# A change to a kernel

A Trainium2 kernel in raw Bass. Each change is traced through the code before it is run; then its result is given, and at the end why.

## The inputs

From the reference program:

~~~python
D_MODEL = 1024
BATCH = 1
SEQ = 256
DEPTH = 2
POOL_WINDOWS = (2, 4, 8, 16)
POOL_WIDTH = 512
POOL_GROUP = POOL_WIDTH // len(POOL_WINDOWS)
N_HEADS = 8
HEAD_DIM = 64
ATTN_WIDTH = N_HEADS * HEAD_DIM
MOBA_BLOCK = 256
MOBA_TOP_K = 3
Q_CHUNK = 64
ROPE_THETA = 10000.0
N_BRANCH = 2
IN_WIDTH = POOL_WIDTH + 3 * ATTN_WIDTH + N_BRANCH * D_MODEL
D_FF = 2816
EPS = 1e-6
NEG = -1e30
GRID_W = 64
NA_HEADS = 8
NA_HEAD_DIM = 64
NA_WIN_ROWS = 8
NA_WIN_COLS = 16
NA_W = NA_HEADS * NA_HEAD_DIM
RET_HEADS = 4
RET_QK_DIM = 128
RET_V_DIM = 256
RET_CHUNK = 128
RET_QK_W = RET_HEADS * RET_QK_DIM
RET_V_W = RET_HEADS * RET_V_DIM
ROPE_BASE = 10000.0
IN_SIZES = (NA_W, NA_W, NA_W, RET_QK_W, RET_QK_W, RET_V_W, RET_V_W, D_MODEL, D_MODEL)
IN_SPLITS = tuple(int(s) for s in np.cumsum(IN_SIZES)[:-1])
D_IN = int(sum(IN_SIZES))
CONV_W = 3
PLE_DIM = 256
LN_EPS = 1e-5
GN_EPS = 1e-6
DEEPNORM_ALPHA = (2.0 * DEPTH) ** 0.25
DEEPNORM_BETA = (8.0 * DEPTH) ** -0.25
def setup_inputs(seed=0):
    out = dict(first_inputs(seed))
    for name, value in second_inputs(seed + 1).items():
        if name != "x":
            out[name + "_2"] = value
    return out
def setup_inputs(seed=0):
    import zlib
    import numpy as np
    out = dict(_drawn_inputs(seed))
    spreads = {}
    factors = {'q_norm': 4.513,
     'k_norm': 4.336,
     'na_rpb_2': 59.161,
     'ret_decay_f_2': 24.512,
     'ret_decay_b_2': 24.624,
     'w_branch_a_2': 2.713,
     'conv_b_2': 8.0}
    for name, (base, spread) in spreads.items():
        noise = np.random.default_rng([zlib.crc32(name.encode()), seed]).standard_normal(out[name].shape)
        drawn = base * np.exp(spread * noise) if base else spread * noise
        out[name] = __import__('jax').numpy.asarray(drawn.astype(out[name].dtype))
    for name, factor in factors.items():
        out[name] = (out[name] * factor).astype(out[name].dtype)
    return out
~~~

## The kernel

This version passes the check below. Parts that the changes do not touch are left out, as marked.

~~~python
from contextlib import ExitStack
import numpy as np
import concourse.bass as bass
from concourse import mybir
F32 = mybir.dt.float32
F32R = mybir.dt.float32r
ACT = mybir.ActivationFunctionType
ALU = mybir.AluOpType
P = 128
T = 256
D = 1024
DT = D // P
TT = T // P
DEPTH = 2
# ... lines 15 to 17 left out
HALVES = HEADS // 2
WINDOWS = (2, 4, 8, 16)
POOL_EDGE = max(WINDOWS)
# ... lines 21 to 26 left out
ALPHA = (2.0 * DEPTH) ** 0.25
# ... lines 28 to 35 left out
MIX1 = 24
MIX2 = 42
# ... lines 38 to 44 stand in the diff
C_G1, C_B1, C_G2, C_B2, C_TAP, C_CONVB = 0, 8, 16, 24, 32, 32 + 3 * FT
C_LF = C_CONVB + FT
C_LB = C_LF + RET_HEADS
COLS2 = C_LB + RET_HEADS
K_IDENT, K_MEAN, K_HEAD = 0, P, 2 * P
# ... lines 50 to 57 left out
    def __init__(self, sem, hybrid, second=0, setup=0, between=0):
        self.sem = sem
        self.per = (hybrid, second)
        self.before = (setup, setup + DEPTH * hybrid + between)
class Place:
    def __init__(self, kind, layer):
        self.kind, self.layer = kind, layer
    def at(self, signal, n):
        return self.layer * signal.per[self.kind] + (signal.before[self.kind] + n)
# ... lines 67 to 69 left out
    for n, (kind, i) in enumerate((("A", 0), ("B", 0), ("A", 1), ("B", 1), ("D", 0))):
        step(kind, i, c0 + n, 0)
    with eng.Fori(0, PAIRS - 3) as turn:
        for n, (kind, lag) in enumerate((("A", 0), ("B", 0), ("D", 1))):
            step(kind, turn + (2 - lag), c0 + 5 + n, turn)
    for n, (kind, lag) in enumerate((("A", 0), ("B", 0), ("D", 1))):
        step(kind, PAIRS - 1 - lag, c0 + FFN_CHUNKS - 4 + n, 0)
    step("D", PAIRS - 1, c0 + FFN_CHUNKS - 1, 0)
def hybrid_and_neighbourhood_kernel(nc, xT, stream, cols1, cols2, pool_w, pT, rpb, consts, out):
    ctx = ExitStack()
    with ctx:
        def sb(name, shape, dt=F32):
            return ctx.enter_context(nc.sbuf_tensor(name, shape, dt))
        def sem(name):
            return ctx.enter_context(nc.semaphore(name))
        def signal(name, hybrid, second=0, setup=0, between=0):
            return Signal(sem(name), hybrid, second, setup, between)
# ... lines 87 to 90 left out
        in_parts = sb("in_parts", [P, 2, DT, T], F32R)
        in_hi, in_lo = in_parts[:, 0, :, :], in_parts[:, 1, :, :]
        att_hi = sb("att_hi", [P, HALVES, T], F32R)
        att_lo = sb("att_lo", [P, HALVES, T], F32R)
        br_parts = sb("br_parts", [P, 2, DT, T], F32R)
        br_hi, br_lo = br_parts[:, 0, :, :], br_parts[:, 1, :, :]
        hid_hi = sb("hid_hi", [P, 2, T], F32R)
        hid_lo = sb("hid_lo", [P, 2, T], F32R)
        ple_hi = sb("ple_hi", [P, 2, T], F32R)
        ple_lo = sb("ple_lo", [P, 2, T], F32R)
# ... lines 101 to 108 stand in the diff
        floor = sb("floor", [P, TT])
        k_floor = sb("k_floor", [P, TT])
        factor = sb("factor", [P, T])
        qk_var = sb("qk_var", [P, TT, 2 * HEADS])
        qk_rs = sb("qk_rs", [P, TT, 2 * HEADS])
        k_cols = sb("k_cols", [P, TT, 2 * P])
        stat = sb("stat", [P, 2, 8])
        group = sb("group", [P, 2, TT, 12])
        soft = sb("soft", [P, 2, TT, T])
        softT = sb("softT", [P, 2, TT, T])
# ... lines 119 to 125 left out
        area5 = sb("area5", [P, DT, T])
        work = area0
# ... lines 128 to 139 left out
        pool_both = area5[:, 0:4, :].rearrange("p a t -> p (a t)")
        pool_cur = area5[:, 4:6, :].rearrange("p a t -> p (a t)")
# ... lines 142 to 146 left out
        ple_out = area3
        ple_gate = area1
# ... lines 149 to 155 stand in the diff
        up_two = ctx.enter_context(nc.psum_tensor("up_two", [P, 2, 2, T], F32))
        banks += [gate_two[:, 0, :, :], gate_two[:, 1, :, :], up_two[:, 0, :, :], up_two[:, 1, :, :]]
# ... lines 158 to 169 left out
        mean_of = konst[:, K_MEAN:K_MEAN + P]
# ... lines 171 to 175 left out
        earlier = konst[:, K_DIST + TT * T:K_DIST + 2 * TT * T]
# ... lines 177 to 189 left out
        small_set = sem("small_set")
# ... lines 191 to 219 left out
        acc_done = signal("acc_done", 2 * (HALVES - 1), HALVES - 1)
# ... lines 221 to 246 left out
        merged_lo = signal("merged_lo", 4, 4)
# ... lines 248 to 277 left out
        ret_ready = signal("ret_ready", 0, RET_HEADS)
        ple_split_hi = signal("ple_split_hi", 0, 1)
# ... lines 280 to 290 stand in the diff
        ln_rstd = signal("ln_rstd", 0, 2)
        ln_scaled = signal("ln_scaled", 0, 2 * DT)
# ... lines 293 to 318 left out
        def _(pool):
            pool.memset(softT[:, 0, 0, :], 0.0).then_inc(warm_set, 1)
            pool.memset(eps6, EPS).then_inc(small_set, 1)
            pool.memset(eps5, LN_EPS).then_inc(small_set, 1)
            pool.memset(minus_half, -0.5).then_inc(small_set, 1)
# ... lines 324 to 329 stand in the diff
                                          if len(base.shape) > 2 else minus_half.broadcast_to([P, TT]), ALU.pow)
            def rest(out, whole, upper):
                return pool.tensor_tensor(out, whole, upper.bitcast(F32), ALU.subtract)
# ... lines 333 to 339 stand in the diff
                here = Place(0, layer)
                norm(here, 0)
# ... lines 342 to 351 left out
                for k in range(len(WINDOWS)):
# ... lines 353 to 356 left out
                    pool.tensor_tensor(sums[k % 2][:, k:4, back:T], src[:, k:4, back:T], src[:, k:4, 0:T - back],
                                       ALU.add).then_inc(pool_step.sem, 1)
# ... lines 359 to 361 left out
                for b in range(2):
                    first = sums[b][:, b:4:2, 0:POOL_EDGE]
                    pool.tensor_tensor(first, first, edge[:, b:4:2, :], ALU.mult).then_inc(pool_step.sem, 1)
                pool.wait_ge(pool_step.sem, here.at(pool_step, 10))
                for g in range(len(WINDOWS)):
                    pool.tensor_tensor(sums[g % 2][:, g, :], sums[g % 2][:, g, :],
                                       small[:, 3 + g:4 + g].broadcast_to([P, T]), ALU.mult).then_inc(pool_step.sem, 1)
# ... lines 369 to 373 left out
            def load_tables(l, n):
# ... lines 375 to 380 left out
                pool.tensor_tensor(rows, rows, masks, ALU.add).then_inc(bias_ready.sem, 1)
            pool.wait_ge(pool_y.sem, DEPTH)
            load_tables(0, 1)
            for layer in range(DEPTH):
# ... lines 385 to 388 left out
                for h in range(RET_HEADS):
                    pool.tensor_tensor(decays[:, h, :], later, cur[:, C_LF + h:C_LF + h + 1].broadcast_to([P, TT * T]),
                                       ALU.mult).then_inc(dist_step.sem, 1)
                    pool.tensor_tensor(backward[:, h, :], earlier, cur[:, C_LB + h:C_LB + h + 1].broadcast_to([P, TT * T]),
                                       ALU.mult).then_inc(dist_step.sem, 1)
# ... lines 394 to 408 left out
                rest(ple_lo[:, :, :], ple_in[:, :, :], ple_hi[:, :, :]).then_inc(ple_split.sem, 1)
# ... lines 410 to 416 left out
        def _(act):
# ... lines 418 to 420 left out
            def chunk_done(here, c, turn=0):
                act.wait_ge(w_used[c % SLOTS], here.uses(c, turn) + 1)
            def split_after(here, c, turn=0):
                split_hi(c % SLOTS, here.uses(c, turn) + 1)
# ... lines 425 to 484 left out
            def turn_halves(here, n, two):
# ... lines 486 to 488 left out
                for at in range(0, P, half):
                    other = at + half if at // half % 2 == 0 else at - half
                    act.dma_start(place[at:at + half], two[other:other + half]).then_inc(qk_turned[n % 2].sem, 16)
# ... lines 492 to 511 left out
            act.wait_ge(small_set, SMALL)
# ... lines 513 to 520 left out
            for layer in range(DEPTH):
# ... lines 522 to 527 left out
                for m in range(MIX1):
# ... lines 529 to 531 left out
                    if m < 4:
# ... lines 533 to 537 left out
                        act.activation(qk_sq[:, m % 2, :], flat(bank[:, :, :]), ACT.Square).then_inc(qk_sq_ready.sem, 1)
# ... lines 539 to 610 left out
            for layer in range(DEPTH):
# ... lines 612 to 617 left out
                def shifted_upper(n, col_b):
                    for k in range(DT):
                        act.wait_ge(ln_scaled.sem, here.at(ln_scaled, DT * n + k + 1))
                        act.activation(br_hi[:, k, :], work[:, k, :], ACT.Identity,
                                       bias=cur[:, col_b + k:col_b + k + 1]).then_inc(xs_hi.sem, 1)
                def shifted(n, col_b):
                    for k in range(DT):
# ... lines 625 to 637 stand in the diff
                        act.wait_ge(x_new.sem, here.at(x_new, 0))
                    bank = banks[4 + m % 2 if m < 38 else m - 34]
# ... lines 640 to 645 left out
                    elif m < 10:
                        two = ret_qk[:, 2 * (m - 6):2 * (m - 5), :]
                        act.activation(two, bank[:, :, :], ACT.Copy).then_inc(mix_evac.sem, 1)
# ... lines 649 to 682 left out
                    if 0 <= m - 18 < RET_HEADS:
                        h = m - 18
                        split_after(here, m)
# ... lines 686 to 688 left out
                    if m == 24:
                        act.wait_ge(ple_in_sem, (layer + 1) * 16)
                        act.activation(ple_hi[:, :, :], ple_in[:, :, :], ACT.Copy).then_inc(ple_split_hi.sem, 1)
                    if 28 <= m < 31:
                        split_after(here, m)
                        merged_upper(here, merged2, br_hi, m - 28)
# ... lines 695 to 703 stand in the diff
                            e = act.activation(ple_out[:, 2 * a:2 * a + 2, :], banks[4 + a][:, :, :], ACT.Copy)
                        e.then_inc(mix_evac.sem, 1)
                        variance(0)
                        shifted_upper(0, C_B1)
                    elif m == 37:
                        split_after(here, m)
# ... lines 710 to 712 left out
                        shifted(0, C_B1)
                    elif not 0 <= m - 18 < RET_HEADS:
                        split_after(here, m)
                def step(kind, i, c, turn):
# ... lines 717 to 719 left out
                    if kind == "A":
                        lower_half(up_gate, gate_two).then_inc(gate_part.sem, 1)
                        act.wait_ge(gate_sum.sem, here.at(gate_sum, i + 1))
                        for a in range(2):
                            mid = cur[:, bass.ds(i * 2 + (C_TAP + FT + a), 1)]
                            add = cur[:, bass.ds(i * 2 + (C_CONVB + a), 1)]
                            e = act.activation(glu_a[:, a, :], up_gate[:, a, :], ACT.Identity, bias=add, scale=mid)
                        e.then_inc(gate_act.sem, 1)
                    if kind == "B":
# ... lines 729 to 736 left out
                        for a in range(2):
                            mid = cur[:, bass.ds(i * 2 + (C_TAP + FT + FT // 2 + a), 1)]
                            add = cur[:, bass.ds(i * 2 + (C_CONVB + FT // 2 + a), 1)]
# ... lines 740 to 745 left out
                        if c == CHUNKS[1] - 3:
                            if layer < DEPTH - 1:
                                split_after(here, c, turn)
# ... lines 749 to 753 left out
                    elif c == CHUNKS[1] - 2:
                        if layer < DEPTH - 1:
                            chunk_done(here, c, turn)
                            split_after(here, c, turn)
# ... lines 758 to 764 stand in the diff
                shifted(1, C_B2)
        @block.vector
        def _(dve):
            def split_lo(s, uses):
                dve.wait_ge(hi_ready[s], uses + 1)
                dve.tensor_tensor(w_lo[:, s, :], raw[:, s, :], w_hi[:, s, :].bitcast(F32), ALU.subtract
                                  ).then_inc(lo_ready[s], 1)
            def chunk_done(here, c, turn=0):
                dve.wait_ge(w_used[c % SLOTS], here.uses(c, turn) + 1)
            def split_after(here, c, turn=0):
                split_lo(c % SLOTS, here.uses(c, turn) + 1)
# ... lines 776 to 783 left out
            def sum_squares(here, n):
                first = squares_of[n][:, 0:2, :]
                for j in range(1, HALVES):
# ... lines 787 to 789 left out
                    dve.tensor_tensor(first, first, squares_of[n][:, 2 * j:2 * j + 2, :], ALU.add).then_inc(sq_sum.sem, 1)
            def norm_factor(here, n):
                dve.wait_ge(rstd_ready.sem, here.at(rstd_ready, n + 1))
                dve.tensor_copy(factor[:, :], rstd_norms[n]).then_inc(factor_ready.sem, 1)
                dve.wait_ge(factor_ready.sem, here.at(factor_ready, n + 1))
            def merged_lower(here, j, merged, upper, lower):
                dve.wait_ge(merged_hi.sem, here.at(merged_hi, j + 1))
                rest(lower[:, 2 * j:2 * j + 2, :], merged[:, 2 * j:2 * j + 2, :], upper[:, 2 * j:2 * j + 2, :]
                     ).then_inc(merged_lo.sem, 1)
# ... lines 799 to 804 left out
            def ffn(here, c0, f, n_next, next_gains):
                final = c0 + FFN_CHUNKS - 1
                def scaled_gate(i):
                    dve.wait_ge(gate_sum.sem, here.at(gate_sum, i + (f * PAIRS + 1)))
                    dve.tensor_tensor(glu_a, glu_a, factors, ALU.mult).then_inc(gate_scaled.sem, 1)
                def scaled_up(i):
                    dve.wait_ge(up_sum.sem, here.at(up_sum, i + (f * PAIRS + 1)))
                    dve.tensor_tensor(glu_b, glu_b, factors, ALU.mult).then_inc(up_scaled.sem, 1)
                def product(i):
                    dve.wait_ge(up_scaled.sem, here.at(up_scaled, i + (f * PAIRS + 1)))
                    dve.wait_ge(gate_act.sem, here.at(gate_act, i + (f * PAIRS + 1)))
                    dve.tensor_tensor(hidden, glu_a, glu_b, ALU.mult).then_inc(prod_ready.sem, 1)
                def step(kind, i, c, turn):
# ... lines 818 to 846 left out
                    elif c == final:
                        for j in range(HALVES):
                            if j < HALVES - 1:
                                dve.wait_ge(acc_done.sem, here.at(acc_done, f * (HALVES - 1) + j + 1))
                            else:
                                chunk_done(here, c)
                            two = x[:, 2 * j:2 * j + 2, :]
                            dve.scalar_tensor_tensor(out=two, in0=banks[j][:, :, :], scalar=0.5, in1=two, op0=ALU.mult,
                                                     op1=ALU.add).then_inc(x_ready.sem, 1)
# ... lines 856 to 889 left out
            def turn_pairs(here, n, two, cos, sin):
# ... lines 891 to 893 left out
                dve.tensor_tensor(turned, turned, table(sin), ALU.mult).then_inc(qk_sin.sem, 1)
                dve.tensor_tensor(two, two, table(cos), ALU.mult).then_inc(qk_cos.sem, 1)
                dve.wait_ge(qk_sin.sem, here.at(qk_sin, n + 1))
                dve.wait_ge(qk_cos.sem, here.at(qk_cos, n + 1))
                dve.tensor_tensor(two, two, turned, ALU.add).then_inc(qk_ready.sem, 1)
# ... lines 899 to 912 left out
            for layer in range(DEPTH):
# ... lines 914 to 916 left out
                for m in range(MIX1):
# ... lines 918 to 926 left out
                    if 6 <= m < 16:
                        branch, j = (m - 8) // HALVES, (m - 8) % HALVES
                        out = u[:, 2 * (m - 6):2 * (m - 5), :] if m < 8 else gates1[branch][:, 2 * j:2 * j + 2, :]
                        dve.tensor_tensor(out, banks[4 + m % 2][:, :, :], factors, ALU.mult).then_inc(mix_scaled.sem, 1)
# ... lines 931 to 935 left out
                    if 3 <= m < 7:
                        p = m - 3
                        two = qk[:, 2 * p:2 * p + 2, :]
                        turn_pairs(here, p, two, K_COS1, K_SIN1)
                        if p >= 2:
                            dve.wait_ge(qk_ready.sem, here.at(qk_ready, p + 1))
                            dve.wait_ge(k_spread.sem, here.at(k_spread, p - 1))
                            dve.tensor_tensor(two, two, banks[p][:, :, :], ALU.mult).then_inc(k_normed.sem, 1)
# ... lines 944 to 980 left out
                    if m >= 20:
                        j = m - 20
                        two = x[:, 2 * j:2 * j + 2, :]
                        dve.tensor_tensor(two, two, banks[j][:, :, :], ALU.add).then_inc(x_ready.sem, 1)
# ... lines 985 to 996 left out
            dve.tensor_tensor(last[:, :, 0:RET_HEADS], steps[3][:, :, 0:RET_HEADS], steps[2][:, :, 0:RET_HEADS],
                              ALU.subtract).then_inc(decay_step, 1)
            dve.tensor_tensor(last[:, :, RET_HEADS:], steps[2][:, :, RET_HEADS:], steps[3][:, :, RET_HEADS:],
                              ALU.subtract).then_inc(decay_step, 1)
            dve.wait_ge(decay_step, 3)
            for layer in range(DEPTH):
# ... lines 1003 to 1020 stand in the diff
                        dve.scalar_tensor_tensor(out=br_lo[:, k, :], in0=work[:, k, :],
                                                 scalar=cur[:, col_b + k:col_b + k + 1],
                                                 in1=br_hi[:, k, :].bitcast(F32), op0=ALU.add, op1=ALU.subtract
# ... lines 1024 to 1029 stand in the diff
                        if lower and k >= 3:
                            shifted_lower(k - 3)
                    if lower:
                        for k in range(DT - 3, DT):
                            shifted_lower(k)
                for m in range(MIX2):
                    chunk_done(here, m)
# ... lines 1037 to 1054 left out
                    if 0 <= m - 18 < RET_HEADS:
# ... lines 1056 to 1058 left out
                        dve.tensor_tensor(gated, gated, banks[6][:, :, :], ALU.mult).then_inc(ret_y.sem, 1)
# ... lines 1060 to 1088 left out
                    if 28 <= m < 32:
# ... lines 1090 to 1093 left out
                        dve.tensor_tensor(part, part, banks[j % 2][:, :, :], ALU.mult).then_inc(branch_evac.sem, 1)
                        dve.wait_ge(branch_evac.sem, here.at(branch_evac, 3 + j))
                        dve.tensor_tensor(merged2[:, f:f + 2, :], merged2[:, f:f + 2, :], part, ALU.add
                                          ).then_inc(merged_ready.sem, 1)
                        if j >= 1:
# ... lines 1099 to 1110 stand in the diff
                        dve.wait_ge(mix_evac.sem, here.at(mix_evac, 29 + j))
                        dve.tensor_tensor(flat(two), flat(two), ple_gate[:, j % 2, :], ALU.mult).then_inc(ple_mul.sem, 1)
                        dve.wait_ge(ple_mul.sem, here.at(ple_mul, j + 1))
                        dve.scalar_tensor_tensor(out=x[:, 2 * j:2 * j + 2, :], in0=x[:, 2 * j:2 * j + 2, :], scalar=ALPHA,
                                                 in1=two, op0=ALU.mult, op1=ALU.add).then_inc(base_ready.sem, 1)
                    if m >= 8 and m % 2 == 0 and (m - 8) // 2 < HALVES:
                        attention_lower(here, (m - 8) // 2)
# ... lines 1118 to 1128 stand in the diff
                    for a in range(2):
                        w = cur[:, bass.ds(i * 2 + (first + a), 1)]
                        e = dve.scalar_tensor_tensor(out=out[:, a, 1:T], in0=bank[:, a, 0:T - 1], scalar=w,
                                                     in1=out[:, a, 1:T], op0=ALU.mult, op1=ALU.add)
                    e.then_inc(left.sem, 1)
                    dve.wait_ge(left.sem, here.at(left, n))
                    for a in range(2):
                        w = cur[:, bass.ds(i * 2 + (first + 2 * FT + a), 1)]
# ... lines 1137 to 1139 left out
                def step(kind, i, c, turn):
# ... lines 1141 to 1149 left out
                    if kind == "B":
# ... lines 1151 to 1163 left out
                        dve.tensor_tensor(hidden, glu_a, glu_b, ALU.mult).then_inc(prod_ready.sem, 1)
# ... lines 1165 to 1169 left out
                        hidden_lower(here, i + 1)
                    if c < CHUNKS[1] - 3 or c == CHUNKS[1] - 3 and layer < DEPTH - 1:
# ... lines 1172 to 1188 stand in the diff
                layer_norm(1, C_G2, C_B2, layer < DEPTH - 1)
        @block.tensor
        def _(pe):
            def take(here, c, turn=0):
                pe.wait_ge(lo_ready[c % SLOTS], here.uses(c, turn) + 1)
            def product(out, whi, wlo, xhi, xlo, start, stop):
                pe.matmul(out, whi, xlo, start=start, stop=False, skip_group_check=True)
                pe.matmul(out, wlo, xhi, start=False, stop=False, skip_group_check=True)
                return pe.matmul(out, whi, xhi, start=False, stop=stop, skip_group_check=True)
            def features(c, outs, hi, lo, tiles, k_first=None, fresh=True, stop=True, tile_done=None):
                s, width = c % SLOTS, len(outs) * P
                def one(f, k):
                    at = k * width + f * P
                    return product(outs[f], w_hi[:, s, at:at + P], w_lo[:, s, at:at + P], hi[:, k, :], lo[:, k, :],
                                   start=fresh and k == 0 and f % 2 == 0, stop=stop and k == tiles - 1)
                if k_first is not None:
                    for k in range(tiles):
                        k_first(k)
                        for f in range(len(outs)):
                            e = one(f, k)
                else:
                    for f in range(len(outs)):
                        for k in range(tiles):
                            e = one(f, k)
                        if tile_done and f < len(outs) - 1:
                            tile_done(f, e)
                return e.then_inc(w_used[s], 1)
            def halves(c, pair, parts, k_first=lambda k: None):
                s = c % SLOTS
                for k in range(DT):
                    k_first(k)
                    for f in range(2):
                        at = k * 2 * P + f * P
                        pe.matmul(pair[:, f, :, :], w_hi[:, s, at:at + P], parts[:, :, k, :], start=k == 0, stop=False,
                                  skip_group_check=True)
# ... lines 1224 to 1226 left out
            def two(bank):
# ... lines 1228 to 1237 left out
            def square_mean(here, n):
# ... lines 1239 to 1241 left out
                for a in range(TT):
                    for f in range(2):
                        e = pe.matmul(means[n][:, a:a + 1], squares_of[n][:, f, a * P:(a + 1) * P], mean_of[:, 0:1],
                                      start=f == 0, stop=f == 1, skip_group_check=True)
                e.then_inc(ss_ready.sem, 1)
            def spread(out, cols):
                for a in range(TT):
                    e = pe.matmul(out[:, a * P:(a + 1) * P], cols(a), ident, start=True, stop=True, skip_group_check=True)
# ... lines 1250 to 1255 stand in the diff
                    for k in range(2):
                        at = k * D + t * P
                        e = product(acc[t], w_hi[:, s, at:at + P], w_lo[:, s, at:at + P], att_hi[:, k, :],
# ... lines 1259 to 1264 stand in the diff
                        take(here, c, turn)
                    if kind == "D":
# ... lines 1267 to 1269 left out
                        else:
                            features(c, acc, hid_hi, hid_lo, 2, fresh=c == c0 + 4, stop=False)
# ... lines 1272 to 1303 left out
            def weigh_values(here, j, keys):
# ... lines 1305 to 1308 left out
                for k in range(TT):
                    n = P * sum(k * P < keys[a] for a in range(TT))
                    for half in range(2):
                        rows = slice(HEAD_DIM * half, HEAD_DIM * (half + 1))
                        h = 2 * j + half
                        e = pe.matmul(banks[7][rows, j % 2, T - n:T], v_tok[:, k, h * HEAD_DIM:(h + 1) * HEAD_DIM],
                                      flat(softT[:, half, :, :])[:, at:at + n], start=k == 0, stop=k == TT - 1,
                                      skip_group_check=True)
# ... lines 1317 to 1322 left out
            for layer in range(DEPTH):
# ... lines 1324 to 1328 left out
                def norm_start(n, c0):
# ... lines 1330 to 1340 left out
                    def start(c):
                        k_first = unscaled(n) if c == c0 else spread_at if c == c0 + 2 else None
                        if layer == 0 and n == 0 and c < 2:
                            k_first = first_pieces(c)
# ... lines 1345 to 1358 left out
                for m in range(MIX1):
# ... lines 1360 to 1377 left out
                    elif 16 <= m < 20:
                        at = (0, 2, 4, 2)[m - 16]
                        outs = two(banks[at]) + two(banks[at + 1])
                        hi, lo = (in_hi, in_lo) if m < 18 else (att_hi, att_lo)
                        features(c, outs, hi, lo, HALVES, tile_done=second_half if m == 19 else None)
                    elif m == 20:
                        features(c, two(banks[m - 20]), in_hi, in_lo, DT, k_first=lambda k: pe.wait_ge(
                            merged_lo.sem, here.at(merged_lo, k // 2 + 1)))
# ... lines 1386 to 1406 left out
                    if m == 10:
                        pe.wait_ge(pool_d.sem, here.at(pool_d, 4))
                        pe.wait_ge(pool_w_ready.sem, here.at(pool_w_ready, 1))
                        for g in range(4):
                            e = pe.matmul(banks[g // 2][:, g % 2, :], pool_cur[:, g * P:(g + 1) * P], sums[g % 2][:, g, :],
                                          start=True, stop=True, skip_group_check=True)
# ... lines 1413 to 1418 left out
                        pe.wait_ge(k_normed.sem, here.at(k_normed, 2))
                        scores(here, (m - 7) // 2, CAUSAL_KEYS)
# ... lines 1421 to 1440 stand in the diff
                    spread_factor(rstd_ln).then_inc(ln_rstd.sem, 1)
                def settled(n):
# ... lines 1443 to 1447 left out
                for m in range(MIX2):
# ... lines 1449 to 1468 left out
                    if m == 0:
                        features(m, two(bank), br_hi, br_lo, DT, k_first=settled(-1))
                    elif m in (4, 5) or 10 <= m < 14:
                        tokens(m, bank, br_hi, br_lo)
                    elif m in (22, 23):
# ... lines 1474 to 1476 left out
                        features(m, two(banks[at]) + two(banks[at + 1]), att_hi, att_lo, HALVES)
                    elif 28 <= m < 32:
# ... lines 1479 to 1492 stand in the diff
                    elif m == 38:
                        features(m, two(bank), br_hi, br_lo, DT, k_first=settled(0))
                    else:
                        features(m, two(bank), br_hi, br_lo, DT)
# ... lines 1497 to 1512 left out
                    if 0 <= m - 16 < RET_HEADS:
# ... lines 1514 to 1517 left out
                        for a in range(TT):
                            for k in range(TT):
                                e = pe.matmul(banks[h % 2][:, a, :], softT[:, h % 2, k, a * P:(a + 1) * P],
                                              ret_v[:, k, h * RET_V:(h + 1) * RET_V], start=k == 0, stop=k == TT - 1,
                                              skip_group_check=True)
# ... lines 1523 to 1532 left out
                def up_start(c):
                    if c < MIX2 + 2:
                        pe.wait_ge(mix_evac.sem, here.at(mix_evac, 30 if c == MIX2 else 32))
# ... lines 1536 to 1542 stand in the diff
def _constants():
    f32 = np.float32
# ... lines 1545 to 1582 left out
        at = i * T + (D_FF if kind == "B" else 0)
# ... lines 1584 to 1588 left out
def _columns(w, n, first=0):
# ... lines 1590 to 1654 left out
~~~

## The check

Each version is built for the chip and then run in the instruction-level simulator with its race detector on. The run must end, and the outputs must be finite and agree with the reference within bounds. A version can fail by a data race, a semaphore race, a deadlock, NaN or inf, wrong values, a read of memory that it has not written, or a refusal by the build. The simulator fills memory that was never written with NaN and refuses most reads of bytes that still belong to an earlier tile.

## Change 1, to the kernel above

~~~diff
--- before.py
+++ after.py
@@ -38,7 +38,7 @@
 CHUNKS = (2 * FFN_CHUNKS + MIX1, MIX2 + FFN_CHUNKS)
 USES = tuple(c // SLOTS for c in CHUNKS)
 STREAM = DEPTH * sum(CHUNKS)
-SMALL = 4 + len(WINDOWS)
+SMALL = 5 + len(WINDOWS)
 C_FFN1, C_MIX, C_FFN2, C_GATE, C_SCALE, C_Q, C_K = 0, 8, 16, 24, 40, 44, 45
 COLS1 = 46
 FT = 2 * D_FF // P
@@ -101,8 +101,9 @@
         konst = sb("konst", [P, CONSTS])
         col1 = sb("col1", [P, DEPTH + 1, COLS1])
         col2 = sb("col2", [P, DEPTH, COLS2])
-        small = sb("small", [P, 8])
+        small = sb("small", [P, 9])
         eps6, eps5, minus_half, floor0 = small[:, 0:1], small[:, 1:2], small[:, 2:3], small[:, 7:8]
+        minus_part = small[:, 8:9]
         decay = sb("decay", [P, 4, DEPTH * 2 * RET_HEADS])
         ms = sb("ms", [P, TT])
         rs = sb("rs", [P, TT])
@@ -149,7 +150,8 @@
         up_other = area1[:, 0, :].rearrange("p (a t) -> p a t", a=2)
         turned_places = ((softT[:, 0, :, :], softT[:, 1, :, :]), (ret_turn, ret_turn2[:, :, :]))
         backward = area3[:, :, :].rearrange("p (h m) t -> p h (m t)", h=RET_HEADS)
-        z_pairs = area5[:, 0:2, :]
+        c_sums = area5[:, 0:2, :]
+        offset_sq = factor
         decays = area5[:, :, :].rearrange("p (h m) t -> p h (m t)", h=RET_HEADS)
         banks = [ctx.enter_context(nc.psum_tensor(f"bank{b}", [P, 2, T], F32)) for b in range(4)]
         gate_two = ctx.enter_context(nc.psum_tensor("gate_two", [P, 2, 2, T], F32))
@@ -280,11 +282,19 @@
         ple_split = signal("ple_split", 0, 1)
         ple_mul = signal("ple_mul", 0, 4)
         base_ready = signal("base_ready", 0, 4)
-        z_ready = signal("z_ready", 0, 2 * HALVES)
-        z_sum = signal("z_sum", 0, 4)
-        mu_ready = signal("mu_ready", 0, 2)
+        first_done = signal("first_done", 0, 1)
+        z_ready = signal("z_ready", 0, 4)
+        shift_ready = signal("shift_ready", 0, 2)
+        x_shifted = signal("x_shifted", 0, 2 * (HALVES - 1))
         c_ready = signal("c_ready", 0, 2 * HALVES)
         c_sq = signal("c_sq", 0, 2 * HALVES)
+        c_sum1 = signal("c_sum1", 0, 2)
+        c_sum2 = signal("c_sum2", 0, 2)
+        csq_sum1 = signal("csq_sum1", 0, 2)
+        csq_sum2 = signal("csq_sum2", 0, 4)
+        offset_ready = signal("offset_ready", 0, 2)
+        offset_squared = signal("offset_squared", 0, 2)
+        centred = signal("centred", 0, 2 * HALVES)
         var_ready = signal("var_ready", 0, 2)
         ln_var = signal("ln_var", 0, 2)
         ln_rs = signal("ln_rs", 0, 2)
@@ -324,6 +334,7 @@
             for g, w in enumerate(WINDOWS):
                 pool.memset(small[:, 3 + g:4 + g], 1.0 / w).then_inc(small_set, 1)
             pool.memset(floor0, HEAD_DIM * EPS * EPS).then_inc(small_set, 1)
+            pool.memset(minus_part, -1.0 / P).then_inc(small_set, 1)
             pool.wait_ge(small_set, SMALL)
             def power(out, base):
                 return pool.tensor_tensor(out, base, minus_half.unsqueeze(1).broadcast_to([P, *base.shape[1:]])
@@ -333,7 +344,13 @@
             def norm(here, n):
                 pool.wait_ge(ms_ready.sem, here.at(ms_ready, n + 1))
                 power(rs[:, :], ms[:, :]).then_inc(rs_ready.sem, 1)
+            def first_sums(here, n):
+                pool.wait_ge(c_ready.sem, here.at(c_ready, HALVES * n + 2))
+                pool.tensor_tensor(c_sums, x[:, 0:2, :], x[:, 2:4, :], ALU.add).then_inc(c_sum1.sem, 1)
+                pool.wait_ge(c_sq.sem, here.at(c_sq, HALVES * n + 2))
+                pool.tensor_tensor(work[:, 0:2, :], work[:, 0:2, :], work[:, 2:4, :], ALU.add).then_inc(csq_sum1.sem, 1)
             def layer_norm(here, n):
+                first_sums(here, n)
                 pool.wait_ge(ln_var.sem, here.at(ln_var, n + 1))
                 power(rs[:, :], ms[:, :]).then_inc(ln_rs.sem, 1)
             for layer in range(DEPTH):
@@ -625,13 +642,16 @@
                         act.wait_ge(ln_scaled.sem, here.at(ln_scaled, DT * n + k + 1))
                         act.activation(x[:, k, :], work[:, k, :], ACT.Identity, bias=cur[:, col_b + k:col_b + k + 1]
                                        ).then_inc(x_new.sem, 1)
-                def centred_squares(n):
+                def shifted_squares(n, pairs):
                     if n == 1:
                         act.wait_ge(x_new.sem, here.at(x_new, DT))
-                    for j in range(HALVES):
+                    for j in pairs:
                         act.wait_ge(c_ready.sem, here.at(c_ready, HALVES * n + j + 1))
                         act.activation(work[:, 2 * j:2 * j + 2, :], x[:, 2 * j:2 * j + 2, :], ACT.Square
                                        ).then_inc(c_sq.sem, 1)
+                def offset_square(n):
+                    act.wait_ge(offset_ready.sem, here.at(offset_ready, n + 1))
+                    act.activation(offset_sq[:, :], banks[6][:, 1, :], ACT.Square).then_inc(offset_squared.sem, 1)
                 for m in range(MIX2):
                     chunk_done(here, m)
                     if m == 0 and layer:
@@ -695,9 +715,16 @@
                     elif m == 31:
                         merged_upper(here, merged2, br_hi, m - 28)
                         split_after(here, m)
-                    elif m == 35:
+                    elif m == 33:
                         split_after(here, m)
-                        centred_squares(0)
+                        shifted_squares(0, (0, 1))
+                    elif m in (34, 35):
+                        if m == 34:
+                            split_after(here, m)
+                        shifted_squares(0, (m - 32,))
+                        if m == 35:
+                            split_after(here, m)
+                            offset_square(0)
                     elif m == 36:
                         split_after(here, m)
                         for a in range(2):
@@ -758,7 +785,8 @@
                     elif not final:
                         split_after(here, c, turn)
                 ffn_walk(act, MIX2, step)
-                centred_squares(1)
+                shifted_squares(1, range(HALVES))
+                offset_square(1)
                 variance(1)
                 if layer < DEPTH - 1:
                     shifted_upper(1, C_B2)
@@ -1003,18 +1031,48 @@
                 here = Place(1, layer)
                 cur = col2[:, layer, :]
                 split_lo(2, here.uses(2))
-                def centred(n):
-                    dve.wait_ge(mu_ready.sem, here.at(mu_ready, n + 1))
-                    mu = banks[6][:, 0:1, :].broadcast_to([P, 2, T])
+                away = banks[6][:, 0:1, :].broadcast_to([P, 2, T])
+                def first_tile(n, k):
+                    if n == 0:
+                        e = dve.scalar_tensor_tensor(out=x[:, k, :], in0=x[:, k, :], scalar=ALPHA, in1=banks[0][:, k, :],
+                                                     op0=ALU.mult, op1=ALU.add)
+                    else:
+                        e = dve.tensor_tensor(x[:, k, :], x[:, k, :], banks[0][:, k, :], ALU.add)
+                    e.then_inc(z_ready.sem, 1)
+                def first_shifted(n):
+                    dve.wait_ge(shift_ready.sem, here.at(shift_ready, n + 1))
+                    dve.wait_ge(z_ready.sem, here.at(z_ready, 2 * n + 2))
+                    dve.tensor_tensor(x[:, 0:2, :], x[:, 0:2, :], away, ALU.add).then_inc(c_ready.sem, 1)
+                def input_shifted(n, j):
+                    two = x[:, 2 * j:2 * j + 2, :]
+                    if n == 0:
+                        e = dve.scalar_tensor_tensor(out=two, in0=two, scalar=ALPHA, in1=away, op0=ALU.mult, op1=ALU.add)
+                    else:
+                        e = dve.tensor_tensor(two, two, away, ALU.add)
+                    e.then_inc(x_shifted.sem, 1)
+                def pair_shifted(n, j):
+                    two = x[:, 2 * j:2 * j + 2, :]
+                    dve.wait_ge(x_shifted.sem, here.at(x_shifted, (HALVES - 1) * n + j))
+                    dve.tensor_tensor(two, two, banks[j][:, :, :], ALU.add).then_inc(c_ready.sem, 1)
+                def shifted_sum(n):
+                    dve.wait_ge(c_sum1.sem, here.at(c_sum1, n + 1))
+                    dve.wait_ge(c_ready.sem, here.at(c_ready, HALVES * n + 3))
+                    dve.tensor_tensor(c_sums, c_sums, x[:, 4:6, :], ALU.add).then_inc(c_sum2.sem, 1)
+                def square_sums(n):
+                    first = work[:, 0:2, :]
+                    for j in (2, 3):
+                        if j == 2:
+                            dve.wait_ge(csq_sum1.sem, here.at(csq_sum1, n + 1))
+                        else:
+                            dve.wait_ge(csq_sum2.sem, here.at(csq_sum2, 2 * n + 1))
+                        dve.wait_ge(c_sq.sem, here.at(c_sq, HALVES * n + j + 1))
+                        dve.tensor_tensor(first, first, work[:, 2 * j:2 * j + 2, :], ALU.add).then_inc(csq_sum2.sem, 1)
+                def centre(n):
+                    offset = banks[6][:, 1:2, :].broadcast_to([P, 2, T])
+                    dve.wait_ge(offset_squared.sem, here.at(offset_squared, n + 1))
                     for j in range(HALVES):
                         two = x[:, 2 * j:2 * j + 2, :]
-                        dve.tensor_tensor(two, two, mu, ALU.subtract).then_inc(c_ready.sem, 1)
-                def pair_sum(n, j):
-                    dve.wait_ge(z_ready.sem, here.at(z_ready, HALVES * n + j + 1))
-                    if j == 2:
-                        dve.wait_ge(z_sum.sem, here.at(z_sum, 2 * n + 1))
-                    dve.tensor_tensor(z_pairs, x[:, 0:2, :] if j == 1 else z_pairs, x[:, 2 * j:2 * j + 2, :], ALU.add
-                                      ).then_inc(z_sum.sem, 1)
+                        dve.tensor_tensor(two, two, offset, ALU.subtract).then_inc(centred.sem, 1)
                 def layer_norm(n, col, col_b, lower=True):
                     def shifted_lower(k):
                         dve.wait_ge(xs_hi.sem, here.at(xs_hi, DT * n + k + 1))
@@ -1024,6 +1082,8 @@
                                                  ).then_inc(xs_ready.sem, 1)
                     dve.wait_ge(ln_rstd.sem, here.at(ln_rstd, n + 1))
                     for k in range(DT):
+                        if k % 2 == 0:
+                            dve.wait_ge(centred.sem, here.at(centred, HALVES * n + k // 2 + 1))
                         dve.scalar_tensor_tensor(out=work[:, k, :], in0=x[:, k, :], scalar=cur[:, col + k:col + k + 1],
                                                  in1=rstd_ln, op0=ALU.mult, op1=ALU.mult
                                                  ).then_inc(ln_scaled.sem, 1)
@@ -1099,12 +1159,20 @@
                             merged_lower(here, j - 1, merged2, br_hi, br_lo)
                         if j == HALVES - 1:
                             merged_lower(here, j, merged2, br_hi, br_lo)
-                    if 32 <= m < 36:
-                        two = x[:, 2 * (m - 32):2 * (m - 31), :]
-                        dve.scalar_tensor_tensor(out=two, in0=two, scalar=ALPHA, in1=banks[m - 32][:, :, :], op0=ALU.mult,
-                                                 op1=ALU.add).then_inc(z_ready.sem, 1)
-                        if m in (33, 34):
-                            pair_sum(0, m - 32)
+                    if m == 32:
+                        for k in range(2):
+                            first_tile(0, k)
+                    elif m == 33:
+                        first_shifted(0)
+                        for j in range(1, HALVES):
+                            input_shifted(0, j)
+                        pair_shifted(0, 1)
+                    elif m == 34:
+                        pair_shifted(0, 2)
+                        shifted_sum(0)
+                    elif m == 35:
+                        pair_shifted(0, 3)
+                        square_sums(0)
                     if m >= 38:
                         j = m - 38
                         two = ple_out[:, 2 * j:2 * j + 2, :]
@@ -1118,11 +1186,11 @@
                     if 0 <= m - 5 < HEADS:
                         softmax_weights(here, m - 5, ALL_KEYS)
                     if m == 35:
-                        centred(0)
+                        centre(0)
                         split_after(here, m)
                     elif m == 36:
+                        layer_norm(0, C_G1, C_B1)
                         split_after(here, m)
-                        layer_norm(0, C_G1, C_B1)
                     elif not 0 <= m - 16 < RET_HEADS:
                         split_after(here, m)
                 def taps(out, bank, i, first, left, done, n):
@@ -1172,17 +1240,24 @@
                         split_after(here, c, turn)
                     elif final:
                         dve.wait_ge(base_ready.sem, here.at(base_ready, 4))
-                        for j in range(HALVES):
-                            if j < HALVES - 1:
-                                dve.wait_ge(acc_done.sem, here.at(acc_done, j + 1))
-                            else:
-                                chunk_done(here, c)
-                            two = x[:, 2 * j:2 * j + 2, :]
-                            dve.tensor_tensor(two, two, banks[j][:, :, :], ALU.add).then_inc(z_ready.sem, 1)
-                            if j in (1, 2):
-                                pair_sum(1, j)
+                        dve.wait_ge(first_done.sem, here.at(first_done, 1))
+                        first_tile(1, 0)
+                        dve.wait_ge(acc_done.sem, here.at(acc_done, 1))
+                        first_tile(1, 1)
+                        first_shifted(1)
+                        input_shifted(1, 1)
+                        input_shifted(1, 2)
+                        dve.wait_ge(acc_done.sem, here.at(acc_done, 2))
+                        pair_shifted(1, 1)
+                        input_shifted(1, 3)
+                        dve.wait_ge(acc_done.sem, here.at(acc_done, 3))
+                        pair_shifted(1, 2)
+                        shifted_sum(1)
+                        chunk_done(here, c)
+                        pair_shifted(1, 3)
+                        square_sums(1)
                 ffn_walk(dve, MIX2, step)
-                centred(1)
+                centre(1)
                 if layer < DEPTH - 1:
                     chunk_done(here, CHUNKS[1] - 2)
                     split_after(here, CHUNKS[1] - 2)
@@ -1250,6 +1325,10 @@
                 return e
             def spread_factor(out):
                 return spread(out, lambda a: rs[:, a:a + 1].broadcast_to([P, P]))
+            def shift(here, n):
+                pe.wait_ge(z_ready.sem, here.at(z_ready, 2 * n + 1))
+                pe.matmul(banks[6][:, 0, :], minus_part.broadcast_to([P, P]), x[:, 0, :], start=True, stop=True
+                          ).then_inc(shift_ready.sem, 1)
             def ffn_final(here, c, f):
                 s = c % SLOTS
                 for t in range(DT):
@@ -1259,6 +1338,11 @@
                                     att_lo[:, k, :], start=False, stop=k == 1)
                     if t % 2:
                         e.then_inc(acc_done.sem if t < DT - 1 else w_used[s], 1)
+                    if here.kind == 1:
+                        if t == 0:
+                            e.then_inc(first_done.sem, 1)
+                        elif t == 1:
+                            shift(here, 1)
             def ffn(here, c0, f, start, parts):
                 def step(kind, i, c, turn):
                     if not (here.kind == 0 and here.layer == 0 and f == 0 and c in (0, 1)):
@@ -1421,20 +1505,26 @@
                 ffn(here, FFN_CHUNKS + MIX1, 1, norm_start(2, FFN_CHUNKS + MIX1), br_parts)
             for layer in range(DEPTH):
                 here = Place(1, layer)
-                def mean(n):
-                    pe.wait_ge(z_sum.sem, here.at(z_sum, 2 * n + 2))
+                def offset(n):
+                    pe.wait_ge(c_sum2.sem, here.at(c_sum2, n + 1))
                     for f in range(2):
-                        pe.matmul(banks[6][:, 0, :], mean_of, z_pairs[:, f, :], start=f == 0, stop=False)
-                    pe.wait_ge(z_ready.sem, here.at(z_ready, HALVES * (n + 1)))
-                    for f in (DT - 2, DT - 1):
-                        e = pe.matmul(banks[6][:, 0, :], mean_of, x[:, f, :], start=False, stop=f == DT - 1)
-                    e.then_inc(mu_ready.sem, 1)
+                        pe.matmul(banks[6][:, 1, :], mean_of, c_sums[:, f, :], start=f == 0, stop=False,
+                                  skip_group_check=True)
+                    pe.wait_ge(c_ready.sem, here.at(c_ready, HALVES * (n + 1)))
+                    for f in range(2):
+                        e = pe.matmul(banks[6][:, 1, :], mean_of, x[:, DT - 2 + f, :], start=False, stop=f == 1,
+                                      skip_group_check=True)
+                    e.then_inc(offset_ready.sem, 1)
                 def variance(n):
-                    for f in range(DT):
-                        pe.wait_ge(c_sq.sem, here.at(c_sq, HALVES * n + f // 2 + 1))
+                    pe.wait_ge(csq_sum2.sem, here.at(csq_sum2, 2 * n + 2))
+                    for f in range(2):
                         for a in range(TT):
-                            e = pe.matmul(banks[7][:, 0, a:a + 1], work[:, f, a * P:(a + 1) * P], mean_of[:, 0:1],
-                                          start=f == 0 and a == 0, stop=f == DT - 1, skip_group_check=True)
+                            pe.matmul(banks[7][:, 0, a:a + 1], work[:, f, a * P:(a + 1) * P], mean_of[:, 0:1],
+                                      start=f == 0 and a == 0, stop=False, skip_group_check=True)
+                    pe.wait_ge(offset_squared.sem, here.at(offset_squared, n + 1))
+                    for a in range(TT):
+                        e = pe.matmul(banks[7][:, 0, a:a + 1], offset_sq[:, a * P:(a + 1) * P], minus_part,
+                                      start=False, stop=True, skip_group_check=True)
                     e.then_inc(var_ready.sem, 1)
                 def ln_factor(n):
                     pe.wait_ge(ln_rs.sem, here.at(ln_rs, n + 1))
@@ -1479,14 +1569,13 @@
                         features(m, two(banks[m % 2]), in_hi, in_lo, DT)
                     elif 32 <= m < 36:
                         features(m, two(banks[m - 32]), br_hi, br_lo, DT, k_first=None if m > 32 else lambda k: pe.wait_ge(
-                            merged_lo.sem, here.at(merged_lo, k // 2 + 1)))
-                        if m == 35:
-                            mean(0)
+                            merged_lo.sem, here.at(merged_lo, k // 2 + 1)),
+                                 tile_done=(lambda f, e: shift(here, 0)) if m == 33 else None)
                     elif m in (36, 37):
                         at = 4 if m == 36 else 2
                         outs = two(banks[at]) + two(banks[at + 1])
                         if m == 36:
-                            features(m, outs, ple_hi, ple_lo, 2)
+                            features(m, outs, ple_hi, ple_lo, 2, k_first=lambda k: offset(0) if k == 1 else None)
                             variance(0)
                         else:
                             features(m, outs, ple_hi, ple_lo, 2, k_first=lambda k: ln_factor(0) if k == 1 else None)
@@ -1536,7 +1625,7 @@
                         halves(c, gate_two if c == MIX2 else up_two, br_parts)
                     return c < MIX2 + 2
                 ffn(here, MIX2, 0, up_start, br_parts)
-                mean(1)
+                offset(1)
                 variance(1)
                 ln_factor(1)
     return nc
~~~

### Trace

1. The hunks in order.
- `SMALL` goes from 8 to 9; `small` grows to [P, 9], column 8 is `minus_part`.
- `z_pairs` becomes `c_sums` (area5 rows 0:2); `offset_sq` aliases `factor`.
- New signals: `first_done`, `shift_ready`, `x_shifted`, `c_sum1`, `c_sum2`, `csq_sum1`, `csq_sum2`, `offset_ready`, `offset_squared`, `centred`; `z_ready` drops to 4 per layer.
- Pool: memset of `minus_part`; `first_sums` writes `c_sums` and `work[:, 0:2]`.
- Act: `shifted_squares` spread over m = 33, 34, 35; `offset_square` reads `banks[6][:, 1, :]`.
- Vector: shifted adds into `x` reading `banks[6][:, 0]`, partial sums, `centre`, new waits in `layer_norm`, new order at m = 36 and at the final chunk.
- Tensor: `shift` into `banks[6][:, 0, :]`, `offset` into `banks[6][:, 1, :]`, `variance` into `banks[7]` with a correction term.

2. Counts. Pool memsets: eps6, eps5, minus_half, four windows, floor0, minus_part = 9 = `5 + len(WINDOWS)`. Per layer: `z_ready` 2 tiles × 2 norms = 4; `x_shifted` 3 × 2 = 6; `c_ready` (1 + 3) × 2 = 8; `c_sq` 2+1+1+4 = 8; `csq_sum2` 2 × 2 = 4; `centred` 8; `first_done` 1, from `t == 0` with `here.kind == 1`. All agree with the declarations. At t == 0 `t % 2` is false, so that matmul carries one increment only.

3. Arithmetic. `shift` gives s = −(1/128)·Σ over partitions of tile 0, per token. c = z + s on all eight tiles: pair 0 is αx + bank0 then + s; pair j is αx + s then + bank j. `offset` sums `c_sums` (pairs 0, 1, 2) and `x[:, 6:8]` with `mean_of`, as the old `mean` did. `variance` adds mean(c²) and Σ_p offset²·(−1/128) = −offset², since the offset is the same on every partition. x − offset = z − mean(z). The values match the old formula.

4. Written-bits. `shift` uses start=True on half 0 of bank 6; `offset` starts with f == 0 on half 1 and clears the bits of the whole bank, not the data. By then `away` is no longer needed: `offset` waits `c_sum2`, which follows the last `input_shifted` on the vector queue. In bank 7, one start at f = 0, a = 0; column 1 finds its bit clear and overwrites; later matmuls add. The sums come out right.

5. `shift` reads `x[:, 0, :]`; `first_shifted` rewrites it. The line `dve.wait_ge(shift_ready.sem, ...n + 1)` closes this. Its own read of `x[:, 0:2]` waits `z_ready` 2n + 2.

6. Bank 6 before `shift(here, 0)` at chunk 33. The last printed vector read is `gated * banks[6]` at m = 18..21. `shift` waits `z_ready` 1, raised by a vector instruction at m = 32, later in that strict-FIFO queue. Scalar users of bank 6 in the omitted lines cannot be seen. For n = 1, banks[6] is `up_two[:, 0]`; `shift(here, 1)` waits `z_ready` 3, behind every vector FFN step, and the product of the last pair depends on the scalar work of step B.

7. Bank 0 at the final chunk. `acc[t]` is defined in omitted lines; the printed waits `acc_done` j + 1 before `banks[j]` show that t = 0 and t = 1 are the two halves of `banks[0]`, a [P, 2, T] fp32 tensor of 2 KiB, one bank. The tensor queue: t = 0 ends with `first_done`, then three products per k of t = 1 write `banks[0][:, 1, :]` with no wait in front. The vector queue: `dve.wait_ge(first_done.sem, 1)`, then `first_tile(1, 0)` reads `banks[0][:, 0, :]`. Is the read ordered against the t = 1 writes? Nothing raised by the vector engine at or after this read is waited on before t = 1: `shift` with its `z_ready` wait comes after t = 1's matmuls. The vector engine waits for `acc_done` 1 only after the read. So a vector read and tensor writes meet in one bank, all 128 partitions, disjoint columns. The Trainium skill, "PSUM — Partial Sum Buffer", states that two engines on one bank × quadrant collide whether they touch the same bytes or disjoint columns, and asks for guarding by bank. This is unordered on both layers.

8. Bank 6 in `centre`. Act reads half 1 in `offset_square`; `centre` waits `offset_squared` n + 1 before its reads, so the two readers are separated. The next tensor writer: `bank = banks[... m - 34]` puts m = 40 on banks[6], long after `settled(0)` at m = 38, which depends on `layer_norm`, which waits on `centred`. Where `rstd_ln` lies is left out.

9. `c_sums` aliases `decays` (area5). Pool writes it after `c_ready` 2, raised at vector m = 33, beyond the retention stage at m = 15..21. For n = 1 it rewrites `c_sums` after `c_ready` 6, downstream of `offset(0)`. Pool reads `x[:, 0:4]`; `centre` overwrites them after `offset_squared` ← `offset_ready` ← `c_sum2` ← `c_sum1`. The chain is complete.

10. Act squares against `centre`. Act reads `x` pair 3 at m = 35, then runs `offset_square`; the scalar queue is FIFO, and `square_sums` also waits `c_sq` 4 before `centre`. `work[:, 0:2]`: pool waits `c_sq` 2, vector waits `csq_sum1`, then `csq_sum2`; `layer_norm` writes `work` after `ln_rstd`, downstream of `variance`. `offset_sq` is written by Act before `variance` reads it, under the wait `offset_squared`.

11. Squares now begin at m = 33 instead of 35, and `work` is area0. Whether area0 still holds live data then (for example `merged2`) is decided in omitted lines. `c_ready` 1 lies behind chunk 33, thus behind all `merged_lo` counts.

12. Deadlock, n = 0. Tensor chunk 33 half-way waits `z_ready` 1; vector m = 32 needs only chunk 32 done. Vector m = 33 needs chunk 33 and `shift_ready` 1, both given. Act m = 33 splits first, then waits `c_ready` 1, 2. Vector m = 34 waits `c_sum1`, from pool after `c_ready` 2. Vector m = 35: `square_sums` waits `c_sq` 4, which Act gives after `c_ready` 4. `centre(0)` waits `offset_squared` 1, which needs `offset(0)` inside chunk 36 at k = 1. Chunk 36 needs its slot split; `split_after(m)` prepares chunk m + SLOTS, so chunk 36 was split at an earlier m. Chunk 37 likewise precedes the vector `split_after(36)`, and the printed `split_lo(2, ...)` implies at least three slots. No cycle. For n = 1, `offset(1)` follows the FFN and its waits are all met by vector work needing only `acc_done` and `w_used`.

13. Legality. Each new vector op has at most one PSUM input; pool touches SBUF only. The stationary operand `minus_part.broadcast_to([P, P])` has the form of the fp32 broadcast in `spread_factor`; the moving [P, 1] operand matches `mean_of[:, 0:1]`. Eight more semaphores net; the total cannot be formed from the printed lines.

14. Weighing. Counts, values and wait cycles close. One place stays open: `first_tile(1, 0)` reads half 0 of bank 0 while t = 1 of `ffn_final` writes half 1, with no semaphore ordering the pair on any schedule. The bytes are disjoint, so a detector that tracks addresses only would let it through; under the bank rule it is a conflict. The forecast is a data race, a PSUM bank conflict on `banks[0]` at the final FFN chunk of the first second-kind layer.

Verdict before the run: it fails with a data race (chance of passing: 36 in 100).

### Result

The version failed with a data race.

~~~text
PsumBankConflict: PSUM bank conflict (core 0): DVE READ(bank0) and the earlier PE WRITE(bank0) both use PSUM bank 0, partitions 0-31, and nothing orders them: the earlier instruction is PE instruction #10740 and engine DVE is only synchronized with PE instructions through #10734.
Prior Instruction I-12142 :  PE Matmult out=[dt.float32@bank0_set+256:[[512, 128], [1, 256]]] in=[dt.float32r@att_hi_set+256:[[1024, 128], [1, 256]], dt.float32r@w_hi_set+5248:[[6144, 128], [1, 128]]] start_tensor_calc=False stop_tensor_calc=True tile_size=(128, 128) tile_position=(0, 0)  update:S[acc_done]++1
Current Instruction I-4005 : DVE TensorTensor wait:S[first_done]>=1 out=[dt.float32@x_set:[[2048, 128], [1, 256]]] in=[dt.float32@x_set:[[2048, 128], [1, 256]], dt.float32@bank0_set:[[512, 128], [1, 256]]] op=AluOpType.add  update:S[z_ready]++1
~~~

## Trying a fix

Step 7 found this fault. `first_done` covers PE through #10734, while PE instruction #10740, the last product of t = 1 (`bank0_set+256`, update `acc_done`), is unordered against `first_tile(1, 0)`. The read has to wait for `acc_done` 1, which leaves `first_done` without a use.

~~~diff
--- before.py
+++ after.py
@@ -283,5 +283,4 @@
         ple_mul = signal("ple_mul", 0, 4)
         base_ready = signal("base_ready", 0, 4)
-        first_done = signal("first_done", 0, 1)
         z_ready = signal("z_ready", 0, 4)
         shift_ready = signal("shift_ready", 0, 2)
@@ -1241,7 +1240,6 @@
                     elif final:
                         dve.wait_ge(base_ready.sem, here.at(base_ready, 4))
-                        dve.wait_ge(first_done.sem, here.at(first_done, 1))
+                        dve.wait_ge(acc_done.sem, here.at(acc_done, 1))
                         first_tile(1, 0)
-                        dve.wait_ge(acc_done.sem, here.at(acc_done, 1))
                         first_tile(1, 1)
                         first_shifted(1)
@@ -1339,9 +1337,6 @@
                     if t % 2:
                         e.then_inc(acc_done.sem if t < DT - 1 else w_used[s], 1)
-                    if here.kind == 1:
-                        if t == 0:
-                            e.then_inc(first_done.sem, 1)
-                        elif t == 1:
-                            shift(here, 1)
+                    if here.kind == 1 and t == 1:
+                        shift(here, 1)
             def ffn(here, c0, f, start, parts):
                 def step(kind, i, c, turn):
~~~

`acc_done` 1 is raised by the last write to `banks[0]`, so both tile reads follow it. It comes before `shift` waits for `z_ready` 3, so no wait cycle arises, and t = 2 moves on to `banks[1]`. Removing `first_done` changes no other count. The remaining risk is a second fault later in the final chunk, in the reuse of bank 6, `work` or `c_sums`, where left-out lines decide; the printed waits appear complete. Chance of passing: 85 in 100.

The patched version passed the check.

The pass confirms that waiting for `acc_done` 1 before `first_tile(1, 0)` orders both tile reads after the writes to `banks[0]`, and that no second fault stops the check; the patched version was not run on a chip. The patch cures the fault. It gives up the part of the change that let tile 0 be read while t = 1 was still being written. The removal of `first_done` was not tested alone.

## Why change 1 failed

The rule is one engine at a time per PSUM bank × quadrant, even for disjoint columns; it comes from the Trainium skill, "PSUM — Partial Sum Buffer". Before the change, `dve.wait_ge(acc_done.sem, here.at(acc_done, j + 1))` held the read until both halves were written.

On a chip (not run), overlap in time raises `PSUM_COLLISION` and mostly gives the reader wrong data, by that page.

The trace in hindsight. Step 7 decided it. One wording there is loose: "three products per k of t = 1" are the three matmuls of one `product` call per k, six matmuls in all. Step 12 holds a false sentence: for n = 1 the vector work of the failing version needs more than `acc_done` and `w_used`, since it also waits for `first_done`, for `shift_ready` 2 in `first_shifted(1)` and for the pool's `c_sum1` in `shifted_sum(1)`. These waits close no cycle, so the step's conclusion stands; in the patched version the wait for `first_done` is gone.

The message settles two doubts. For two engines in PSUM, as here, the checker goes by bank × quadrant, not bytes (step 14). The mapping of `acc[1]` to half 1 of bank 0, inferred in step 7 because its definition is left out, is confirmed by `bank0_set+256`.

Steps 6, 8 and 11 rested partly on left-out lines: scalar users of bank 6, the place of `rstd_ln`, and live data in area0. The trace named no second fault, and the run of the patched version showed none.

To carry over. When a change raises a signal earlier so that another engine can read part of a PSUM result, check which bank and which 32-partition quadrants the matmuls after that signal write. If they share a bank and a quadrant with the read, even in other columns, either a wait on the reader must stand before them or the reader must wait until they are done.
